# A change to a kernel

A Trainium2 kernel in raw Bass. Each change is traced through the code before it is run; then its result is given, and at the end why.

## The inputs

From the reference program:

~~~python
D_MODEL = 2048
BATCH = 1
SEQ = 1024
DEPTH = 1
CHUNK = 64
HEAD_DIM = 64
N_HEADS = 16
N_KV_HEADS = 2
GROUP = N_HEADS // N_KV_HEADS
ATTN_WIDTH = N_HEADS * HEAD_DIM
KV_WIDTH = N_KV_HEADS * HEAD_DIM
WINDOW = 128
WINDOW_CHUNKS = WINDOW // CHUNK
BAND = WINDOW_CHUNKS * CHUNK
N_BUCKETS = 32
MAX_DISTANCE = 128
CONV_WIDTH = D_MODEL // 2
CONV_K = 3
D_MIX = ATTN_WIDTH + CONV_WIDTH
SPLIT_SIZES = (ATTN_WIDTH, KV_WIDTH, KV_WIDTH, ATTN_WIDTH,
               CONV_WIDTH, CONV_WIDTH, CONV_WIDTH, CONV_WIDTH)
SPLIT_POINTS = tuple(int(s) for s in np.cumsum(SPLIT_SIZES)[:-1])
IN_COLS = int(sum(SPLIT_SIZES))
EPS = 1e-6
NEG = -1e30
kernel_name = "hymba_swa_sink_shortconv_t5bias"
_drawn_inputs = setup_inputs
def setup_inputs(seed: int = 0) -> dict:
    key = jax.random.key(seed)
    ks = jax.random.split(key, 9)
    f32 = jnp.float32
    x = jax.random.normal(ks[0], (BATCH, SEQ, D_MODEL), f32)
    norm_w = 1.0 + 0.02 * jax.random.normal(ks[1], (DEPTH, D_MODEL), f32)
    w_in = jax.random.normal(ks[2], (DEPTH, D_MODEL, IN_COLS), f32) * D_MODEL ** -0.5
    sinks = jax.random.normal(ks[3], (DEPTH, N_HEADS), f32)
    conv_w = jax.random.normal(ks[4], (DEPTH, CONV_K, CONV_WIDTH), f32) * CONV_K ** -0.5
    conv_b = 0.01 * jax.random.normal(ks[5], (DEPTH, CONV_WIDTH), f32)
    w_out = jax.random.normal(ks[6], (DEPTH, D_MIX, D_MODEL), f32) * D_MIX ** -0.5
    rel_bias = 0.5 * jax.random.normal(ks[7], (N_BUCKETS, N_HEADS), f32)
    final_norm_w = 1.0 + 0.02 * jax.random.normal(ks[8], (D_MODEL,), f32)
    return {"x": x, "norm_w": norm_w, "w_in": w_in, "sinks": sinks,
            "conv_w": conv_w, "conv_b": conv_b, "w_out": w_out,
            "rel_bias": rel_bias, "final_norm_w": final_norm_w}
def setup_inputs(seed=0):
    import zlib
    import numpy as np
    out = dict(_drawn_inputs(seed))
    spreads = {}
    factors = {'norm_w': 3.449, 'sinks': 64.0, 'conv_b': 61.587, 'final_norm_w': 8.186, 'rel_bias': 5.706}
    for name, (base, spread) in spreads.items():
        noise = np.random.default_rng([zlib.crc32(name.encode()), seed]).standard_normal(out[name].shape)
        drawn = base * np.exp(spread * noise) if base else spread * noise
        out[name] = __import__('jax').numpy.asarray(drawn.astype(out[name].dtype))
    for name, factor in factors.items():
        out[name] = (out[name] * factor).astype(out[name].dtype)
    return out
~~~

## The kernel

This version passes the check below. Parts that the changes do not touch are left out, as marked.

~~~python
import math
from contextlib import ExitStack
import numpy as np
import concourse.bass as bass
from concourse import mybir
F32 = mybir.dt.float32
F32R = mybir.dt.float32r
ALU = mybir.AluOpType
ACT = mybir.ActivationFunctionType
AX_X = mybir.AxisListType.X
P = 128
D = 2048
S = 1024
CHUNK = 64
HEAD = 64
# ... lines 16 to 21 left out
TAPS = 3
BUCKETS = 32
MAX_DISTANCE = 128
EPS = 1e-6
NEG = -1e30
SCALE = 1.0 / math.sqrt(HEAD)
REL = 192
LB = BAND + 1
N = 512
ST = S // P
KT = D // P
HK = KT // 2
QP = HK // 2
UNITS = S // CHUNK * KVH
GROUPS = CONV // P
# ... lines 37 to 41 left out
GATES, QKV, CONV0, OUT0, OUT1 = 0, 1, 2, 6, 7
BLOCKS = 8
ORDER = [(2, 1, 3, 6, 7, 5, 4)] + [(2, 1, 6, 7, 5, 3, 4)] * 5 + [(1, 2, 3, 6, 7, 5, 4), (2, 1, 6, 7, 5, 3, 4)]
AT = [{p: i for i, p in enumerate(o)} for o in ORDER]
ON_CHIP = (GATES, OUT0)
W_HOME = {1: (0, 0), 2: (0, 1), 3: (0, 1), 6: (0, 0), 7: (0, 0), 5: (1, 0), 4: (1, 1)}
X_HOME = {1: (0, 0), 2: (0, 1), 3: (1, 1), 6: (1, 1), 7: (0, 0), 5: (1, 0), 4: (1, 1)}
WIDE = (4, 5, 4, 4, 4, 4, 4, 4)
LEN = 7 * QP
STEPS = BLOCKS * LEN
# ... lines 52 to 57 stand in the diff
QKV_PARTS = (2, 3, 5, 6)
QKV_STORES = (4, 7, 11, 14)
UNIT0 = CONV0 * LEN + 5
UNIT = 12
def at(b, p, q=0):
    return b * LEN + AT[b][p] * QP + q
def place(n):
    return n // LEN, ORDER[n // LEN][n % LEN // QP], n % QP
def copy_count(b, p, t):
    return sum(3 * w for w in WIDE[:b]) + COPIED[b].index(p) * WIDE[b] + t + 1
def sum_count(b, p, t):
    return sum(4 * w for w in WIDE[:b]) + ADDED[b].index(p) * WIDE[b] + t + 1
def tiles_done(b, p, t):
    return sum(7 * (w - 1) for w in WIDE[:b]) + AT[b][p] * (WIDE[b] - 1) + t + 1
BANK, BANK_BEFORE = {}, {}
def _banks():
    held, free, loose = {}, [0, 1, 2, 3, 4, 5], []
    for b in range(BLOCKS):
# ... lines 76 to 81 left out
        for p in ORDER[b]:
# ... lines 83 to 87 left out
            goes_on = {6: 1, 7: 6}.get(p)
            if p == 3 and b not in ON_CHIP:
                goes_on = 5
            mine = []
            for t in range(WIDE[b]):
                if goes_on:
                    k = BANK[b, goes_on, t]
# ... lines 95 to 100 left out
                BANK[b, p, t] = k
                BANK_BEFORE[b, p, t] = held.get(k)
                held[k] = (b, p, t)
                mine.append(k)
            free += loose
            loose = []
# ... lines 107 to 112 stand in the diff
def x_pair(n):
    return (n + 2) % 4
def _slots():
    holder, loads, stores = {}, {}, {}
    for n in range(STEPS):
        b = n // LEN
# ... lines 119 to 175 left out
def t5_one_hot():
    rel = np.arange(REL) - (BAND - 1)
    n = -rel
    half = BUCKETS // 2
# ... lines 180 to 188 left out
def build(nc, x, norm_w, w_in, sinks, conv_w, conv_b, w_out, rel_bias, final_norm_w, one_hot, out):
    ctx = ExitStack()
    with ctx:
        def sem(name):
            return ctx.enter_context(nc.semaphore(name))
# ... lines 194 to 207 left out
        X = 184 * KB
        x_main = sb("x_main", [P, XH, 2, N], X, F32R)
        x_far = [sb(f"x_far{i}", [P, 2, 2, N], Z + (48 + 8 * i) * KB, F32R) for i in range(2)]
        M = 204 * KB
        ident = sb("ident", [P, P], M)
        cols = sb("cols", [P, (TAPS + 1) * GROUPS + KT], M + 512)
        small = sb("small", [P, 128], M + 704)
        ssq = sb("ssq", [P, ST, 4], M + 1216)
        scratch = sb("scratch", [P, N], M + 1344)
# ... lines 217 to 251 left out
        y_back = [raw[:, 1, 0:HK, :].rearrange("p (t a) c -> p t (a c)", t=4),
                  z[:, 1, 0:HK, :].rearrange("p (t a) c -> p t (a c)", t=4)]
        final_row = raw[:, 0, 0:4, :].rearrange("p a c -> p (a c)")
# ... lines 255 to 263 left out
        y_ssq = small[:, 40:48]
        y_var = small[:, 48:56]
        y_rstd = small[:, 56:64]
        sink_row = small[:, 64:80]
        banks = ctx.enter_context(nc.psum_tensor("banks", [P, 8, N], F32))
# ... lines 269 to 307 left out
        step_done = sem("step_done")
        tile_done = sem("tile_done")
        copy_ready = sem("copy_ready")
        sum_ready = sem("sum_ready")
# ... lines 312 to 354 left out
        y_squared = sem("y_squared")
# ... lines 356 to 358 left out
        y_weighted = sem("y_weighted")
        y_var_ready = sem("y_var_ready")
        y_rstd_ready = sem("y_rstd_ready")
        y_final = sem("y_final")
        y_final_act = sem("y_final_act")
        out_stored = sem("out_stored")
# ... lines 365 to 368 left out
        out_v = out[0].rearrange("(t p) d -> p t d", p=P)
# ... lines 370 to 391 left out
        def wait_raw(engine, b, c, q):
            parts = sum(2 if CONV0 <= i < OUT0 else 1 for i in range(b + 1))
# ... lines 394 to 401 left out
        def _(sp):
# ... lines 403 to 429 left out
            def load_x(n):
                b, p, q = place(n)
                made = GATES if b < OUT0 else OUT0
# ... lines 433 to 485 left out
            def load_qk(u):
# ... lines 487 to 489 left out
                for c in range(2):
                    half = slice(c * HEAD, (c + 1) * HEAD)
# ... lines 492 to 532 left out
            def load_back(h):
                for i in ((1, 2) if h else (0, 3)):
                    sp.wait_ge(y_stored[i], 16)
                if h == 0:
                    sp.wait_ge(w_lo_ready, at(OUT1, 5, QP - 1) + 1)
                sp.dma_start(y_back[h], y_v[:, 4 * h:4 * h + 4, :]).then_inc(y_back_loaded[h], 16)
            def load_final_row():
                sp.wait_ge(w_lo_ready, at(OUT1, 7, 1) + 1)
                sp.dma_start(final_row, bass.AP(tensor=final_norm_w.tensor, offset=0, ap=[[0, P], [1, D]])
                             ).then_inc(final_row_loaded, 16)
            def store_out_1(t):
                sp.wait_ge(y_final, t + 1)
                sp.dma_start(out_v[:, 4 + t, 3 * N:], e[:, 1, t, :]).then_inc(out_stored, 16)
                sp.dma_start(out_v[:, 4 + t, 2 * N:3 * N], e[:, 2, t, :]).then_inc(out_stored, 16)
            def store_out_0(t):
                sp.wait_ge(y_final, 4 + 2 * t + 1)
                sp.dma_start(out_v[:, t, 3 * N:], e[:, 3, t, :]).then_inc(out_stored, 16)
                sp.wait_ge(y_final, 4 + 2 * t + 2)
                sp.dma_start(out_v[:, t, 2 * N:3 * N], e[:, 0, t, :]).then_inc(out_stored, 16)
# ... lines 552 to 586 left out
            for n in range(-3, STEPS):
# ... lines 588 to 593 left out
                for quarter in range(4):
# ... lines 595 to 660 left out
                    elif b == OUT1:
# ... lines 662 to 678 left out
                if n + 2 < STEPS:
                    b, p, q = place(n + 2)
                    if b + 1 < BLOCKS:
                        if p == 3:
                            load_raw(b + 1, 0, QP + q)
                        elif p == 7:
                            load_raw(b + 1, 0, q)
                        elif p == 5:
                            load_raw(b + 1, 1, q)
                        elif p == 4:
# ... lines 689 to 697 stand in the diff
            pool.memset(minus_half, -0.5).then_inc(constants_made, 1)
            pool.wait_ge(constants_made, 1)
            pool.affine_select(out=ident[:, :], in_=ident[:, :], compare_op=ALU.not_equal, fill=1.0, base=0,
                               pattern=[[-1, P]], channel_multiplier=1).then_inc(constants_made, 1)
            pool.wait_ge(constants_made, 2)
            def x_inv_std(tiles, turn):
                pool.wait_ge(x_squared, 7 + 2 * turn)
                pool.wait_ge(cols_ready, 4)
                pool.tensor_tensor(x_var[:, tiles], x_ssq[:, tiles], x_ssq_lo[:, tiles], ALU.add).then_inc(x_var_ready, 1)
                pool.wait_ge(x_var_ready, 2 * turn + 1)
                pool.tensor_scalar(x_var[:, tiles], x_var[:, tiles], 1.0 / D, EPS, ALU.mult, ALU.add
# ... lines 709 to 728 left out
            def more_s1():
                pool.wait_ge(more_loaded[2], 16)
                pool.wait_ge(more_loaded[3], 16)
                pool.tensor_tensor(a21, a21, a22, ALU.add).then_inc(more_s_ready, 1)
            def more_s2():
                pool.wait_ge(more_lo_ready, AT[QKV][1] + 1)
                pool.wait_ge(more_s_ready, 1)
                pool.tensor_tensor(a11, a21, a11, ALU.subtract).then_inc(more_s_ready, 1)
            def more_s4():
                pool.wait_ge(more_lo_ready, AT[QKV][2] + 1)
                pool.wait_ge(more_s_ready, 2)
                pool.tensor_tensor(a12, a12, a11, ALU.subtract).then_inc(more_s_ready, 1)
            def more_s3():
                pool.wait_ge(more_lo_ready, AT[QKV][6] + 1)
                pool.wait_ge(more_s_ready, 3)
                pool.tensor_tensor(a11, a22, a11, ALU.subtract).then_inc(more_s_ready, 1)
            def store_y(i, c, h):
                p = (ORDER[OUT0][1], 5, 5, 4)[i]
                pool.wait_ge(y_begun, 16 * ST)
                pool.wait_ge(sum_ready, sum_count(OUT0, p, 3))
                pool.dma_start(y_v[:, 4 * h:4 * h + 4, c * N:(c + 1) * N], e[:, i, :, :], accum_op=ALU.add
# ... lines 750 to 756 stand in the diff
            for n in range(-2, STEPS):
                for quarter in range(4):
                    if (n, quarter) in VAR_AT:
                        t = VAR_AT[n, quarter]
                        x_inv_std(slice(t, t + 1), TILES1.index(t) + 1)
                    for l in X_LO_AT.get((n, quarter), ()):
# ... lines 763 to 769 left out
                b, p, q = place(n + 2) if n + 2 < STEPS else (BLOCKS, 0, 0)
# ... lines 771 to 780 left out
                for l in (2 * n + 3, 2 * n + 4):
                    if l < 2 * STEPS and l // (2 * LEN) == OUT0:
                        store_x(pool, l // 2, l % 2)
                if n == at(OUT0, 3):
                    store_y(0, 0, 0)
                if n == OUT1 * LEN + 1:
                    pool.wait_ge(step_done, n)
                    store_y(1, 1, 1)
                if n == OUT1 * LEN + 3:
                    pool.wait_ge(step_done, n)
                    store_y(2, 0, 1)
                if n == OUT1 * LEN + 5:
                    pool.wait_ge(step_done, n)
                    store_y(3, 1, 0)
            for i in range(ST):
                y_inv_std(i)
        @block.scalar
        def _(act):
            def w_hi(n):
# ... lines 800 to 811 left out
                if n >= NW:
                    act.wait_ge(step_done, n - NW + 1)
                k = h * HK + 2 * q
                act.activation(w_ring[:, n % NW, :, 0, :], raw[:, c, k:k + 2, :], ACT.Copy).then_inc(w_hi_ready, 1)
            def x_hi(n, i):
# ... lines 817 to 819 left out
                made = 0 if b == GATES else 1
# ... lines 821 to 827 left out
                elif p == 6:
                    act.wait_ge(t2_ready, QP * made + q + 1)
                elif p == 7:
                    act.wait_ge(t3_ready, QP * made + q + 1)
                elif p == 5:
                    act.wait_ge(t1_ready, t1_count(b, q))
                else:
                    act.wait_ge(t4_ready, QP * made + q + 1)
                for was, j in X_BEFORE[n, i]:
                    act.wait_ge(step_done, was + 1)
                    if was // LEN in ON_CHIP and not is_parted(was):
                        act.wait_ge(x_stored[was // LEN == OUT0][S_TURN[was, j][0]], S_TURN[was, j][1])
                act.activation(x_halves(n)[i][:, 0, :], z[:, h, kt16, :], ACT.Copy).then_inc(x_hi_ready, 1)
            def square_x0(c, t):
# ... lines 842 to 846 left out
                act.activation(square, x_cols[c][:, t, :], ACT.Square,
                               accum_out=(x_ssq if c else x_ssq_lo)[:, t:t + 1]).then_inc(x_squared, 1)
            def square_x(t):
                i = TILES1.index(t)
                act.wait_ge(x_part_loaded[(1, 2, 0, 5)[t - 4]], 32 if t == 7 else 48)
                for c in range(2):
                    act.wait_ge(x_squared, 7 + 2 * i + c)
                    act.activation(square, x_tile[t][c], ACT.Square,
                                   accum_out=(x_ssq if c else x_ssq_lo)[:, t:t + 1]).then_inc(x_squared, 1)
            def scale_x_lo(t):
                act.wait_ge(x_rstd_ready, 1 + TILES1.index(t) + 1)
                act.activation(x_tile[t][0], x_tile[t][0], ACT.Copy, scale=x_rstd[:, t:t + 1]).then_inc(x_scaled_lo, 1)
            def scale_x_hi(t):
                act.wait_ge(x_rstd_ready, 1 + TILES1.index(t) + 1)
                act.activation(x_tile[t][1], x_tile[t][1], ACT.Copy, scale=x_rstd[:, t:t + 1]).then_inc(x_scaled_hi, 1)
# ... lines 862 to 866 left out
            def park_hi(j):
# ... lines 868 to 873 left out
                act.wait_ge(x_lo_ready, x_index(at(GATES, 5, j // 2), j % 2) + 1)
                act.activation(z[:, 1, j, :].bitcast(F32R), z[:, 0, HK + j, :], ACT.Copy).then_inc(park_hi_ready, 1)
            def copy_out(b, p, t):
# ... lines 877 to 910 left out
                if t < WIDE[b] - 1:
                    act.wait_ge(tile_done, tiles_done(b, p, t))
                else:
                    act.wait_ge(step_done, at(b, p, QP - 1) + 1)
                act.activation(e_tile(b, to, t), banks[:, BANK[b, p, t], :], ACT.Copy).then_inc(copy_ready, 1)
            def tanh_gate(i, half):
                to = (1, 0, 0, 0)[i]
                p = (ORDER[GATES][1], 5, 5, 4)[i]
                act.wait_ge(sum_ready, sum_count(GATES, p, 3))
# ... lines 920 to 945 left out
            def qkv_hi(i):
# ... lines 947 to 953 left out
                if QKV_KEYS[i]:
                    act.activation(stage_more[:, :].bitcast(F32R), e_more[:, i, :], ACT.Copy).then_inc(qkv_hi_ready, 1)
            def exp_logits(u):
# ... lines 957 to 959 left out
                for j in range(PAIRS):
                    op = act.activation(probs[:, j, :], logits[u % 2][:, j, :], ACT.Exp, bias=row_min[:, j:j + 1],
                                        scale=-1.0, accum_out=row_sum[:, j:j + 1])
# ... lines 963 to 967 left out
            def turn_p(u):
                act.wait_ge(probs_turned, u + 1)
                act.activation(pt_hi[:, :], pt_ps, ACT.Copy).then_inc(pt_hi_ready, 1)
# ... lines 971 to 976 left out
            def tanh_conv(b, h):
                if h:
                    act.wait_ge(sum_ready, sum_count(b, 5, 3))
                    act.wait_ge(conv_step, conv_count(b, 1))
                    act.activation(e[:, 0, 0:2, :], e[:, 1, 2:4, :], ACT.Tanh, scale=0.5).then_inc(conv_tanh, 1)
                else:
                    act.wait_ge(sum_ready, sum_count(b, 4, 3))
                    act.wait_ge(conv_step, conv_count(b, 8))
                    act.activation(e[:, 2, 0:2, :], e[:, 3, 2:4, :], ACT.Tanh, scale=0.5).then_inc(conv_tanh, 1)
            def square_y(r, i, t):
                c, h = ((0, 0), (1, 1), (0, 1), (1, 0))[i]
                if i < 2:
                    act.wait_ge(resid_added[i], t // 2 + 1)
                elif i == 2:
                    act.wait_ge(sum_ready, sum_count(OUT1, 3, t))
                else:
                    act.wait_ge(sum_ready, sum_count(OUT1, 4, t))
                if r > 0:
                    act.wait_ge(y_squared, r)
                act.activation(scratch[:, :], e[:, i, t, :], ACT.Square, accum_out=ssq[:, 4 * h + t, c:c + 1]
                               ).then_inc(y_squared, 1)
            def square_back(r, h, t):
                act.wait_ge(y_back_loaded[h], 16)
                act.wait_ge(y_squared, r)
                act.activation(square_dump, y_back[h][:, t, :], ACT.Square, accum_out=ssq[:, 4 * h + t, 2:3]
                               ).then_inc(y_squared, 1)
            def scale_back(h, t):
                act.wait_ge(y_rstd_ready, 4 * (1 - h) + t + 1)
                act.wait_ge(y_weighted, (4 if h else 8) + t + 1)
                act.activation(y_back[h][:, t, :], y_back[h][:, t, :], ACT.Copy, scale=y_rstd[:, 4 * h + t:4 * h + t + 1]
                               ).then_inc(y_final_act, 1)
            def store_back(h, t):
                act.wait_ge(y_final_act, 4 * (1 - h) + t + 1)
                act.dma_start(out_v[:, 4 * h + t, 0:2 * N], y_back[h][:, t, :]).then_inc(out_stored, 16)
# ... lines 1011 to 1023 left out
            for n in range(STEPS):
                b, p, q = place(n)
                i = AT[b][p]
                for quarter in range(4):
# ... lines 1028 to 1098 left out
                    if b == OUT1:
                        if i == 2 and q == 3:
                            square_y(quarter, 0, quarter)
# ... lines 1102 to 1105 left out
                        if (i, q) == (5, 2):
                            square_y(12 + quarter, 1, quarter)
                        if (i, q) == (5, 3) and quarter >= 2:
                            square_y(14 + quarter, 2, quarter - 2)
                        if (i, q) == (6, 0) and quarter in (1, 2):
                            square_y(17 + quarter, 2, quarter + 1)
                        if (i, q) == (6, 1) and quarter < 2:
                            scale_back(1, quarter)
                        if (i, q) == (6, 2) and quarter < 2:
                            scale_back(1, 2 + quarter)
# ... lines 1116 to 1125 stand in the diff
                b, p, q = place(n)
                c, h = W_HOME[p]
                k = h * HK + 2 * q
                dve.wait_ge(w_hi_ready, n + 1)
                dve.tensor_tensor(w_ring[:, n % NW, :, 1, :], raw[:, c, k:k + 2, :], w_ring[:, n % NW, :, 0, :],
                                  ALU.subtract).then_inc(w_lo_ready, 1)
            def x_lo(n, i):
                b, p, q = place(n)
                h, k = X_HOME[p]
                half = x_halves(n)[i]
                dve.wait_ge(x_hi_ready, x_index(n, i) + 1)
                dve.tensor_tensor(half[:, 1, :], z[:, h, k * HK + 2 * q + i, :], half[:, 0, :], ALU.subtract
                                  ).then_inc(x_lo_ready, 1)
            def place_0(k):
                i = ORDER0.index(k)
                dve.wait_ge(x0_turned, i + 1)
                if k >= HK:
                    dve.tensor_scalar(z[:, 0, k, :], banks[:, BANK0[k], :], norm_col[:, k:k + 1], None, ALU.mult
                                      ).then_inc(x0_placed, 1)
                else:
                    dve.wait_ge(factors_ready, 1)
                    dve.scalar_tensor_tensor(out=z[:, 0, k, :], in0=banks[:, BANK0[k], :], scalar=norm_col[:, k:k + 1],
                                             in1=factor_row, op0=ALU.mult, op1=ALU.mult).then_inc(x0_placed, 1)
            def square_last_low():
                for i in (3, 4):
                    dve.wait_ge(x_part_loaded[i], 16)
                dve.tensor_tensor(squares, x_cols[0][:, 3, :], x_cols[0][:, 3, :], ALU.mult).then_inc(cols_ready, 1)
                dve.wait_ge(cols_ready, 3)
                dve.tensor_reduce(x_ssq_lo[:, 3:4], squares, AX_X, ALU.add).then_inc(cols_ready, 1)
            def take_p2(t):
                dve.wait_ge(factors_ready, 1)
                if t < 3:
                    dve.wait_ge(tile_done, tiles_done(GATES, 2, t))
                else:
                    dve.wait_ge(step_done, at(GATES, 2, QP - 1) + 1)
# ... lines 1161 to 1163 left out
                dve.tensor_tensor(e[:, 0, t, :], banks[:, BANK[GATES, 2, t], :], factor_row, ALU.mult
                                  ).then_inc(copy_ready, 1)
            def t1_from_turn(k):
                dve.wait_ge(x1_turned, k + 1 if k < 4 else HK)
                dve.wait_ge(x0_placed, KT)
                dve.scalar_tensor_tensor(out=z[:, 1, k, :], in0=banks[:, BANK1[k % 4], :], scalar=norm_col[:, k:k + 1],
                                         in1=z[:, 0, k, :], op0=ALU.mult, op1=ALU.subtract).then_inc(t1_ready, 1)
# ... lines 1171 to 1176 left out
            def park_lo(j):
                dve.wait_ge(park_hi_ready, j + 1)
                if j < STAGED:
                    dve.tensor_tensor(park_stage[j][:, 1, :].bitcast(F32R), z[:, 0, HK + j, :], park_stage[j][:, 0, :],
                                      ALU.subtract).then_inc(park_lo_ready, 1)
# ... lines 1182 to 1185 left out
            def s1(b, q):
# ... lines 1187 to 1189 left out
                dve.tensor_tensor(raw[:, 1, k, :], raw[:, 1, k, :], raw[:, 1, high, :], ALU.add).then_inc(s1_ready, 1)
            def s2(b, q):
                k = slice(2 * q, 2 * q + 2)
                dve.wait_ge(w_lo_ready, at(b, 1, q) + 1)
                dve.wait_ge(s1_ready, QP * b + q + 1)
                dve.tensor_tensor(raw[:, 0, k, :], raw[:, 1, k, :], raw[:, 0, k, :], ALU.subtract).then_inc(s2_ready, 1)
            def s4(b, q):
                k, high = slice(2 * q, 2 * q + 2), slice(HK + 2 * q, HK + 2 * q + 2)
                dve.wait_ge(w_lo_ready, at(b, 2, q) + 1)
                dve.wait_ge(s2_ready, QP * b + q + 1)
                dve.tensor_tensor(raw[:, 0, high, :], raw[:, 0, high, :], raw[:, 0, k, :], ALU.subtract).then_inc(s4_ready, 1)
            def s3(b, q):
                k, high = slice(2 * q, 2 * q + 2), slice(HK + 2 * q, HK + 2 * q + 2)
                dve.wait_ge(w_lo_ready, at(b, 6, q) + 1)
                dve.wait_ge(s4_ready, QP * b + q + 1)
                dve.tensor_tensor(raw[:, 0, k, :], raw[:, 1, high, :], raw[:, 0, k, :], ALU.subtract).then_inc(s3_ready, 1)
            def t1(b, q):
                k = slice(2 * q, 2 * q + 2)
                dve.wait_ge(mix_loaded[q], 16)
                dve.wait_ge(mix_loaded[8 + q], 16)
                dve.tensor_tensor(z[:, 1, k, :], z[:, 1, k, :], z[:, 0, k, :], ALU.subtract).then_inc(t1_ready, 1)
            def t2(b, q):
                k, high = slice(2 * q, 2 * q + 2), slice(HK + 2 * q, HK + 2 * q + 2)
                dve.wait_ge(x_lo_ready, x_index(at(b, 3, q), 1) + 1)
                dve.wait_ge(t1_ready, t1_count(b, q))
                dve.tensor_tensor(z[:, 1, high, :], z[:, 1, high, :], z[:, 1, k, :], ALU.subtract).then_inc(t2_ready, 1)
            def t3(b, q):
                k, high = slice(2 * q, 2 * q + 2), slice(HK + 2 * q, HK + 2 * q + 2)
                dve.wait_ge(x_lo_ready, x_index(at(b, 1, q), 1) + 1)
                dve.wait_ge(t2_ready, (QP if b == OUT0 else 0) + q + 1)
                dve.tensor_tensor(z[:, 0, k, :], z[:, 1, high, :], z[:, 0, k, :], ALU.subtract).then_inc(t3_ready, 1)
            def t4(b, q):
                high = slice(HK + 2 * q, HK + 2 * q + 2)
                dve.wait_ge(x_lo_ready, x_index(at(b, 6, q), 1) + 1)
# ... lines 1224 to 1226 left out
                dve.tensor_tensor(z[:, 1, high, :], z[:, 1, high, :], z[:, 0, high, :], ALU.subtract).then_inc(t4_ready, 1)
            def sums(b, p, t):
                if t == 0 and p == 5:
                    if b == QKV:
                        dve.wait_ge(gate_stored[1], 16)
                    elif b == CONV0:
                        dve.wait_ge(qkv_stored, 16 * QKV_STORES[1])
                    elif CONV0 < b <= OUT0:
# ... lines 1235 to 1243 stand in the diff
                ps = banks[:, BANK[b, p, t], :]
                e0, e1, e2, e3 = (e_tile(b, i, t) for i in range(4))
                if p in (1, 2):
                    dve.wait_ge(copy_ready, copy_count(b, ORDER[b][0], t))
                    dve.tensor_tensor(e0, e0, ps, ALU.add).then_inc(sum_ready, 1)
                elif p == 6:
                    dve.wait_ge(copy_ready, copy_count(b, 3, t))
                    dve.tensor_tensor(e2, e2, ps, ALU.add).then_inc(sum_ready, 1)
                elif p == 5 and b in ON_CHIP:
                    dve.wait_ge(copy_ready, copy_count(b, 7, t))
                    dve.tensor_tensor(e1, e3, ps, ALU.add)
                    dve.wait_ge(sum_ready, sum_count(b, 6, t))
                    dve.tensor_tensor(e2, e2, ps, ALU.add).then_inc(sum_ready, 1)
                elif p == 5:
                    dve.wait_ge(copy_ready, copy_count(b, 7, t))
                    dve.tensor_tensor(e1, e3, ps, ALU.add).then_inc(sum_ready, 1)
                elif p == 3:
                    dve.wait_ge(copy_ready, copy_count(b, 6, t))
                    if b == OUT1:
                        dve.wait_ge(resid_added[2], t // 2 + 1)
                    dve.tensor_tensor(e2, e2, ps, ALU.add).then_inc(sum_ready, 1)
                else:
                    dve.wait_ge(sum_ready, sum_count(b, 5, t))
                    if b == OUT1:
                        dve.wait_ge(resid_added[3], 2)
                    dve.tensor_tensor(e3, e3, ps, ALU.subtract).then_inc(sum_ready, 1)
            def silu_gate(i, half):
                at_tanh = (1, 0, 0, 0)[i]
                pair = slice(2 * half, 2 * half + 2)
                dve.wait_ge(gate_tanh, 2 * i + half + 1)
                dve.scalar_tensor_tensor(out=e[:, i, pair, :], in0=e[:, at_tanh, pair, :], scalar=1.0,
                                         in1=e[:, i, pair, :], op0=ALU.add, op1=ALU.mult).then_inc(gate_ready, 1)
            def more_lo(p):
# ... lines 1277 to 1279 left out
                dve.tensor_tensor(xw[:, i % 2, 1, :, :], x_raw[:, c, h * HK:(h + 1) * HK, :], xw[:, i % 2, 0, :, :],
                                  ALU.subtract).then_inc(more_lo_ready, 1)
# ... lines 1282 to 1288 left out
            def relative_table():
                dve.wait_ge(step_done, LEN)
# ... lines 1291 to 1293 left out
                dve.tensor_scalar(rel_tab, banks[0:HEADS, 6, 0:REL], -1.0, None, ALU.mult).then_inc(rel_copied, 1)
            def attention_setup():
                dve.wait_ge(qkv_stored, 16 * QKV_STORES[3])
                dve.wait_ge(step_done, CONV0 * LEN)
# ... lines 1298 to 1300 left out
                for kv in range(KVH):
                    for par in range(2):
                        rows = slice(par * CHUNK, (par + 1) * CHUNK)
                        sink = sink_row[rows, :].rearrange("p (v j a) -> p v j a", v=KVH, a=2)[:, kv, :, par]
                        dve.tensor_scalar(logits[kv][rows, :, BAND], sink, -1.0, None, ALU.mult).then_inc(edges_written, 1)
                dve.memset(u_buf[:, :, 0:2], 0.0).then_inc(edges_written, 1)
            def shift_logits(u):
# ... lines 1308 to 1314 left out
                dve.scalar_tensor_tensor(out=logits[kv][:, :, lo:BAND], in0=logit_ps[:, :, 1, lo:],
                                         scalar=-SCALE, in1=bias[:, kv * PAIRS:(kv + 1) * PAIRS, lo:],
                                         op0=ALU.mult, op1=ALU.add).then_inc(logits_read, 1)
                dve.wait_ge(logits_read, u * 2 + 1)
                dve.scalar_tensor_tensor(out=logits[kv][:, :, lo:BAND], in0=logit_ps[:, :, 0, lo:],
                                         scalar=-SCALE, in1=logits[kv][:, :, lo:BAND],
                                         op0=ALU.mult, op1=ALU.add).then_inc(logits_read, 1)
# ... lines 1322 to 1326 left out
                dve.tensor_reduce(row_min, logits[kv][:, :, :], AX_X, ALU.min).then_inc(min_ready, 1)
# ... lines 1328 to 1334 left out
            def turn_v_lo(chunk):
                dve.wait_ge(v_hi_ready, chunk + 1)
                dve.tensor_tensor(v_cur[:, :, 1, :], v_ps[:, 0:P].rearrange("p (h d) -> p h d", h=KVH), v_cur[:, :, 0, :],
                                  ALU.subtract).then_inc(v_ready, 1)
            def turn_p_lo(u):
                dve.wait_ge(pt_hi_ready, u + 1)
                dve.tensor_tensor(pt_lo[:, :], pt_ps, pt_hi[:, :], ALU.subtract).then_inc(pt_lo_ready, 1)
            def gate_output(u):
# ... lines 1343 to 1351 left out
                dve.scalar_tensor_tensor(out=o_mix[:, :, :], in0=o_mix[:, :, :], scalar=0.5, in1=g_cur[:, :, :],
                                         op0=ALU.mult, op1=ALU.mult).then_inc(o_ready, 1)
            def conv_u(b, h):
# ... lines 1355 to 1357 left out
                dve.wait_ge(sum_ready, sum_count(b, 3 if h else 1, 3))
                dve.tensor_tensor(u_buf[:, :, 2 + h * N:2 + (h + 1) * N], e[:, src, 2:4, :], e[:, src, 0:2, :], ALU.mult
                                  ).then_inc(conv_step, 1)
            def conv_taps(b, h, taps_now):
                first = 9 if h else 2
                for tap in taps_now:
                    for g in range(2):
                        i = first + 2 * (2 - tap) + g
                        dve.wait_ge(conv_step, conv_count(b, first - 1 if tap == 2 else i - 2))
# ... lines 1367 to 1369 left out
                        if tap == 2:
                            dve.tensor_scalar(y, u, taps[:, 2, col:col + 1], taps[:, 3, col:col + 1],
                                              ALU.mult, ALU.add).then_inc(conv_step, 1)
                        else:
                            dve.scalar_tensor_tensor(out=y, in0=u, scalar=taps[:, tap, col:col + 1], in1=y,
                                                     op0=ALU.mult, op1=ALU.add).then_inc(conv_step, 1)
            def conv_mix(b, h):
# ... lines 1377 to 1383 left out
                dve.scalar_tensor_tensor(out=mix, in0=y_buf[:, :, h * N:(h + 1) * N], scalar=0.5, in1=mix,
                                         op0=ALU.mult, op1=ALU.mult).then_inc(conv_step, 1)
                dve.wait_ge(conv_step, conv_count(b, i + 1))
                dve.tensor_tensor(mix, mix, gate, ALU.mult).then_inc(conv_step, 1)
            def add_resid(i, half):
                pair = slice(2 * half, 2 * half + 2)
                dve.wait_ge(resid_loaded[i], 16)
                if i == 2:
                    dve.wait_ge(copy_ready, copy_count(OUT1, 6, 2 * half + 1))
                else:
                    dve.wait_ge(sum_ready, sum_count(OUT1, (ORDER[OUT1][1], 5, 3, 5)[i], 2 * half + 1))
                dve.tensor_tensor(e[:, i, pair, :], e[:, i, pair, :], resid[i][:, pair, :], ALU.add
                                  ).then_inc(resid_added[i], 1)
            def weight_y(t):
                dve.wait_ge(final_row_loaded, 16)
                dve.wait_ge(y_squared, 4)
                dve.tensor_tensor(e[:, 0, t, :], e[:, 0, t, :], final_row[:, 2 * N:3 * N], ALU.mult
                                  ).then_inc(y_weighted, 1)
            def weight_back(h, t):
                dve.wait_ge(final_row_loaded, 16)
                dve.wait_ge(y_squared, (4 if h else 8) + t + 1)
                dve.tensor_tensor(y_back[h][:, t, :], y_back[h][:, t, :], final_row[:, 0:2 * N], ALU.mult
                                  ).then_inc(y_weighted, 1)
            def y_variance(i):
                tile = (4 + i) % 8
                dve.wait_ge(y_squared, 17 + i)
                dve.tensor_reduce(y_ssq[:, tile:tile + 1], ssq[:, tile, 0:3], AX_X, ALU.add).then_inc(y_var_ready, 1)
                dve.wait_ge(y_var_ready, 2 * i + 1)
                dve.tensor_scalar(y_var[:, tile:tile + 1], y_ssq[:, tile:tile + 1], 1.0 / D, EPS, ALU.mult, ALU.add
                                  ).then_inc(y_var_ready, 1)
            def finish_1(t):
                rstd = y_rstd[:, 4 + t:5 + t]
                dve.wait_ge(y_rstd_ready, t + 1)
                dve.scalar_tensor_tensor(out=e[:, 1, t, :], in0=e[:, 1, t, :], scalar=rstd,
                                         in1=final_row[:, 3 * N:], op0=ALU.mult, op1=ALU.mult)
                dve.scalar_tensor_tensor(out=e[:, 2, t, :], in0=e[:, 2, t, :], scalar=rstd,
                                         in1=final_row[:, 2 * N:3 * N], op0=ALU.mult, op1=ALU.mult).then_inc(y_final, 1)
            def finish_0(t):
                rstd = y_rstd[:, t:t + 1]
                dve.wait_ge(y_rstd_ready, 4 + t + 1)
# ... lines 1424 to 1429 stand in the diff
            place_0(8)
            place_0(9)
            w_lo(0)
            x_lo(0, 0)
            x_lo(0, 1)
            dve.wait_ge(rows_turned, 2)
            dve.tensor_copy(cols[:, 0:(TAPS + 1) * GROUPS], banks[:, 7, KT:KT + (TAPS + 1) * GROUPS]).then_inc(cols_ready, 1)
# ... lines 1437 to 1441 left out
            for n in range(STEPS):
                b, p, q = place(n)
                i = AT[b][p]
                for quarter in range(4):
                    if q == QP - 1 and quarter > 0 and p in ADDED[b] and not (b == OUT1 and p == 4):
                        sums(b, p, quarter - 1)
                    if quarter == 0 and n > 0 and q == 0:
                        was_b, was_p, _ = place(n - 1)
                        if was_p in ADDED[was_b]:
                            for t in range(3, WIDE[was_b]):
                                sums(was_b, was_p, t)
                    if (n, quarter) == FACTORS_AT:
                        dve.wait_ge(factors_turned, 1)
                        dve.tensor_copy(factor_row, banks[:, FACTOR_BANK, :]).then_inc(factors_ready, 1)
# ... lines 1456 to 1466 left out
                    if quarter == 0:
                        l = 2 * n + 3
                        if X_TABLED <= l < 2 * STEPS and l // (2 * LEN) in ON_CHIP:
# ... lines 1470 to 1569 left out
                    if b == OUT1:
# ... lines 1571 to 1588 left out
                        if (i, q, quarter) == (6, 0, 1):
                            y_variance(0)
                            y_variance(1)
                        if (i, q, quarter) == (6, 0, 3):
                            finish_1(0)
                            finish_1(1)
                        if (i, q, quarter) == (6, 1, 0):
                            y_variance(2)
# ... lines 1597 to 1606 stand in the diff
                i = ORDER0.index(k)
                part = 3 + k // 4 if k < HK else min((k - HK) // 2, 2)
                pe.wait_ge(x_part_loaded[part], 16)
                bank = BANK0[k]
                had = [j for j in ORDER0[:i] if BANK0[j] == bank]
                if k == 11:
# ... lines 1613 to 1617 left out
                for t in range(4):
                    op = pe.transpose(banks[:, bank, t * P:(t + 1) * P], x_cols[k // HK][:, t, k % HK * P:(k % HK + 1) * P],
                                      ident[:, :])
                op.then_inc(x0_turned, 1)
            def turn_rows():
# ... lines 1623 to 1625 left out
                pe.transpose(banks[:, 7, KT:KT + rows], setup_rows[0:rows, :], ident[0:rows, 0:rows]).then_inc(rows_turned, 1)
            def turn_factors():
                pe.wait_ge(x_rstd_ready, 1)
                pe.wait_ge(x0_placed, HK)
                for t in range(4):
                    op = pe.matmul(banks[:, FACTOR_BANK, t * P:(t + 1) * P], x_rstd[:, t:t + 1].to_broadcast([P, P]),
                                   ident[:, :], start=True, stop=True)
                op.then_inc(factors_turned, 1)
            def turn_x1(k):
                bank = BANK1[k % 4]
# ... lines 1636 to 1643 left out
                elif bank < 4:
                    pe.wait_ge(copy_ready, copy_count(GATES, 2, bank))
                else:
                    pe.wait_ge(x0_placed, KT - (7 - bank))
                for t in range(4, 8):
                    op = pe.transpose(banks[:, bank, (t - 4) * P:(t - 3) * P], x_tile[t][k // HK][:, k % HK * P:(k % HK + 1) * P],
                                      ident[:, :])
                op.then_inc(x1_turned, 1)
            def wait_bank(b, p, t):
# ... lines 1653 to 1656 left out
                if was is None:
# ... lines 1658 to 1660 left out
                    pe.wait_ge(copy_ready, copy_count(*was))
                else:
                    pe.wait_ge(sum_ready, sum_count(*was))
                if b == OUT0 and p in (1, 2):
                    pe.wait_ge(o_summed, UNITS)
                    pe.wait_ge(pt_lo_ready, UNITS)
# ... lines 1667 to 1681 stand in the diff
                        left, right = xw[:, AT[b][p] % 2, wi, kt, :], a[:, xi, :]
# ... lines 1683 to 1688 stand in the diff
                if b in ON_CHIP:
                    pe.wait_ge(x_lo_ready, x_index(n, 1) + 1)
                else:
                    pe.wait_ge(x_loaded[x_pair(n)], X_TURN[n])
                if b == QKV and q == 0:
                    pe.wait_ge(more_lo_ready, AT[b][p] + 1)
            def queries_by_keys(u):
                pe.wait_ge(qk_loaded, u * 64 + 64)
                if u == 0:
                    pe.wait_ge(rel_copied, 2)
                    pe.wait_ge(sum_ready, sum_count(QKV, 4, 4))
# ... lines 1700 to 1716 left out
            def probs_by_values(u):
# ... lines 1718 to 1722 left out
                pe.matmul(banks[:, 5, :], v_pair, pt_hi[:, :], start=True, stop=False)
                pe.matmul(banks[:, 5, :], v_pair, pt_lo[:, :], start=False, stop=True).then_inc(pv_done, 1)
            def extras(n, quarter):
# ... lines 1726 to 1731 left out
                if (n, quarter) == (QKV * LEN + 6, 0):
                    pe.wait_ge(rel_loaded, 48)
                    pe.wait_ge(sum_ready, sum_count(GATES, 4, 3))
                    pe.matmul(banks[0:HEADS, 6, 0:REL], rel_rows, hot_rows, start=True, stop=True
# ... lines 1736 to 1747 left out
            first = (TAPS + 1) * GROUPS
            pe.transpose(banks[:, 7, 0:KT], setup_rows[first:, :], ident[first:first + KT, first:first + KT]
# ... lines 1750 to 1756 left out
            for t in range(4):
                product(GATES, 2, 0, t, 0, (0,))
# ... lines 1759 to 1762 left out
            for t in range(4):
                product(GATES, 2, 0, t, 0, (2,))
            pe.wait_ge(x_lo_ready, 1)
            for t in range(4):
                product(GATES, 2, 0, t, 0, (1,))
            for n in range(STEPS - TAIL):
                b, p, q = place(n)
                for t in range(WIDE[b]):
                    if t < 4:
                        extras(n, t)
                    if t == 0:
# ... lines 1774 to 1792 stand in the diff
    import concourse.bacc as _bacc
    from concourse import mybir as _mybir
    from concourse.bass_utils import run_bass_kernel_spmd as _run
    nc = _bacc.Bacc("TRN2", target_bir_lowering=False, num_devices=1)
    given = {name: _np.ascontiguousarray(inputs[name]) for name in _INS}
# ... lines 1798 to 1802 left out
    args.append(nc.dram_tensor("out_0_dram", (1, S, D), F32, kind="ExternalOutput").ap())
# ... lines 1804 to 1806 left out
~~~

## The check

Each version is built for the chip and then run in the instruction-level simulator with its race detector on. The run must end, and the outputs must be finite and agree with the reference within bounds. A version can fail by a data race, a semaphore race, a deadlock, NaN or inf, wrong values, a read of memory that it has not written, or a refusal by the build. The simulator fills memory that was never written with NaN and refuses most reads of bytes that still belong to an earlier tile. The race detector takes semaphore waits and drains, with what follows from them, as order. Queue order serves between TensorE's matmuls and transposes, except in the row-tile case below; on another engine it does not order a compute instruction's write after an earlier compute instruction's read, whatever the distance. It also counts as data races, when nothing orders them, two engines on one PSUM bank and 32-partition quadrant, reads included; two matmuls from different row tiles of one tiling mode into one bank and quadrant; and two Pool instructions in which different Q7 cores both read or both write the same 16 partitions, the cores being counted from each operand's start partition. A wait on an engine's compute instruction covers its earlier compute instructions. Most reads of SBUF or PSUM bytes last written under another tensor's name are refused, padding included.

## Change 1, to the kernel above

~~~diff
--- before.py
+++ after.py
@@ -52,6 +52,7 @@
 NW = 3
 XH = 5
 TAIL = 3
+HALVES = (slice(0, N // 2), slice(N // 2, N))
 COPIED = [(o[0], 3, 7) if b in ON_CHIP else (o[0], 6, 7) for b, o in enumerate(ORDER)]
 ADDED = [(o[1], 6, 5, 4) if b in ON_CHIP else (o[1], 5, 3, 4) for b, o in enumerate(ORDER)]
 QKV_KEYS = (True, False, True, False)
@@ -107,6 +108,7 @@
             if not (p in (1, 6) or (p == 5 and b not in ON_CHIP)):
                 loose = mine
 _banks()
+LAST_BANKS = (BANK[OUT1, 4, 3], BANK[OUT1, 3, 0])
 def is_parted(n):
     return n < QP
 X_PLACE, X_BEFORE, X_TURN, S_TURN = {}, {}, {}, {}
@@ -689,9 +691,15 @@
                             load_raw(b + 1, 1, QP + q)
             for t in range(4):
                 store_out_1(t)
-            for t in range(4):
+            for t in range(3):
                 store_out_0(t)
-            sp.wait_ge(out_stored, 16 * 3 * ST)
+            sp.wait_ge(y_final, 4 + 7)
+            sp.dma_start(out_v[:, 3, 2 * N:3 * N], e[:, 0, 3, :]).then_inc(out_stored, 16)
+            sp.wait_ge(y_final_act, 8)
+            sp.dma_start(out_v[:, 3, 0:N], y_back[0][:, 3, 0:N]).then_inc(out_stored, 16)
+            sp.wait_ge(y_final, 4 + 8)
+            sp.dma_start(out_v[:, 3, 3 * N:], e[:, 3, 3, :]).then_inc(out_stored, 16)
+            sp.wait_ge(out_stored, 16 * (3 * ST + 1))
         @block.gpsimd
         def _(pool):
             pool.memset(ident[:, :], 0.0).then_inc(constants_made, 1)
@@ -750,7 +758,7 @@
                                ).then_inc(y_stored[i], 16)
             def y_inv_std(i):
                 tile = (4 + i) % 8
-                pool.wait_ge(y_var_ready, 2 * i + 2)
+                pool.wait_ge(y_var_ready, (2 * i + 2, 7 + i, 15)[(i > 3) + (i > 6)])
                 pool.tensor_tensor(y_rstd[:, tile:tile + 1], y_var[:, tile:tile + 1], minus_half[:, 0:1], ALU.pow
                                    ).then_inc(y_rstd_ready, 1)
             x_inv_std(slice(0, 4), 0)
@@ -1116,10 +1124,25 @@
                         if (i, q) == (6, 2) and quarter >= 2:
                             store_back(1, 2 * quarter - 4)
                             store_back(1, 2 * quarter - 3)
-            for t in range(4):
-                square_y(20 + t, 3, t)
+            def square_last(r, t, c, at):
+                act.wait_ge(sum_ready, sum_count(OUT1, 4, t) + (1 if at == 1 and t == 3 else 0))
+                act.wait_ge(y_squared, r)
+                act.activation(scratch[:, c], e[:, 3, t, c], ACT.Square, scale=1.0 / math.sqrt(D),
+                               accum_out=ssq[:, t, at:at + 1]).then_inc(y_squared, 1)
+            for t in range(3):
+                square_last(20 + t, t, slice(0, N), 1)
+                if t == 2:
+                    square_last(23, 3, HALVES[0], 3)
                 scale_back(0, t)
                 store_back(0, t)
+            square_last(24, 3, HALVES[1], 1)
+            act.wait_ge(y_rstd_ready, 8)
+            act.wait_ge(y_weighted, 12)
+            for c in range(2):
+                act.activation(y_back[0][:, 3, c * N:(c + 1) * N], y_back[0][:, 3, c * N:(c + 1) * N], ACT.Copy,
+                               scale=y_rstd[:, 3:4]).then_inc(y_final_act, 1)
+            act.wait_ge(y_final_act, 9)
+            act.dma_start(out_v[:, 3, N:2 * N], y_back[0][:, 3, N:2 * N]).then_inc(out_stored, 16)
         @block.vector
         def _(dve):
             def w_lo(n):
@@ -1235,9 +1258,7 @@
                         dve.wait_ge(conv_stored[1], 16 * (b - CONV0))
                     elif b == OUT1:
                         dve.wait_ge(y_stored[1], 16)
-                if b == OUT1 and p == 4 and t == 3:
-                    dve.wait_ge(step_done, STEPS - TAIL + 1)
-                elif t < WIDE[b] - 1:
+                if t < WIDE[b] - 1:
                     dve.wait_ge(tile_done, tiles_done(b, p, t))
                 else:
                     dve.wait_ge(step_done, at(b, p, QP - 1) + 1)
@@ -1424,6 +1445,12 @@
                 dve.scalar_tensor_tensor(out=e[:, 3, t, :], in0=e[:, 3, t, :], scalar=rstd,
                                          in1=final_row[:, 3 * N:], op0=ALU.mult, op1=ALU.mult).then_inc(y_final, 1)
                 dve.tensor_scalar(e[:, 0, t, :], e[:, 0, t, :], rstd, None, ALU.mult).then_inc(y_final, 1)
+            def finish_last():
+                rstd = y_rstd[:, 3:4]
+                dve.wait_ge(y_rstd_ready, 8)
+                dve.tensor_scalar(e[:, 0, 3, :], e[:, 0, 3, :], rstd, None, ALU.mult).then_inc(y_final, 1)
+                dve.scalar_tensor_tensor(out=e[:, 3, 3, :], in0=e[:, 3, 3, :], scalar=rstd,
+                                         in1=final_row[:, 3 * N:], op0=ALU.mult, op1=ALU.mult).then_inc(y_final, 1)
             dve.wait_ge(rows_turned, 1)
             dve.tensor_copy(norm_col, banks[:, 7, 0:KT]).then_inc(cols_ready, 1)
             dve.wait_ge(cols_ready, 1)
@@ -1597,10 +1624,33 @@
                             y_variance(3)
                         if (i, q) == (6, 1) and quarter >= 2:
                             finish_1(quarter)
-            for t in range(4):
+            def last_sum(half):
+                if half:
+                    dve.wait_ge(step_done, STEPS - TAIL + 1)
+                else:
+                    dve.wait_ge(tile_done, tiles_done(OUT1, 4, 2) + 1)
+                    dve.wait_ge(sum_ready, sum_count(OUT1, 5, 3))
+                c = HALVES[half]
+                dve.tensor_tensor(e[:, 3, 3, c], e[:, 3, 3, c], banks[:, LAST_BANKS[half], 0:N // 2], ALU.subtract
+                                  ).then_inc(sum_ready, 1)
+            dve.wait_ge(y_squared, 12)
+            dve.tensor_reduce(y_ssq[:, 0:4], ssq[:, 0:4, 0:3:2], AX_X, ALU.add).then_inc(y_var_ready, 1)
+            dve.wait_ge(y_var_ready, 9)
+            dve.tensor_scalar(y_var[:, 0:4], y_ssq[:, 0:4], 1.0 / D, EPS, ALU.mult, ALU.add).then_inc(y_var_ready, 1)
+            def last_variance(t, at, squared, made):
+                dve.wait_ge(y_squared, squared)
+                dve.wait_ge(y_var_ready, made)
+                dve.tensor_tensor(y_var[:, t:t + 1], y_var[:, t:t + 1], ssq[:, t, at:at + 1], ALU.add).then_inc(y_var_ready, 1)
+            for t in range(3):
                 sums(OUT1, 4, t)
-                y_variance(4 + t)
+                last_variance(t, 1, 21 + t, 10 + t)
+                if t == 2:
+                    last_sum(0)
                 finish_0(t)
+            last_variance(3, 3, 24, 13)
+            last_sum(1)
+            last_variance(3, 1, 25, 14)
+            finish_last()
         @block.tensor
         def _(pe):
             def turn_x0(k):
@@ -1667,15 +1717,15 @@
             def warm(count):
                 for _ in range(count):
                     pe.matmul(banks[:, BANK[GATES, 2, 0], 0:P], ident[:, :], ident[:, :], start=True, stop=True)
-            def product(b, p, kt, t, n, parts=(0, 1, 2)):
-                bank = banks[:, BANK[b, p, t], :]
+            def product(b, p, kt, t, n, parts=(0, 1, 2), cols=slice(0, N), bank=None):
+                bank = banks[:, BANK[b, p, t], :] if bank is None else bank
                 w, a = w_ring[:, n % NW, kt % 2, :, :], x_halves(n)[kt % 2]
                 goes_on = p in (6, 7) or (p == 3 and b not in ON_CHIP)
                 first = kt == 0 and not goes_on
                 for i in parts:
                     wi, xi = ((0, 0), (0, 1), (1, 0))[i]
                     if b >= OUT0:
-                        left, right = a[:, xi, t * P:(t + 1) * P], w[:, wi, :]
+                        left, right = a[:, xi, t * P:(t + 1) * P], w[:, wi, cols]
                     elif t < 4:
                         left, right = w[:, wi, t * P:(t + 1) * P], a[:, xi, :]
                     else:
@@ -1683,6 +1733,10 @@
                     op = pe.matmul(bank, left, right, start=(first and i == 0), stop=(kt == HK - 1 and i == 2),
                                    skip_group_check=goes_on)
                 return op
+            def last_product(half, kt, n):
+                if half and kt == 0:
+                    pe.wait_ge(sum_ready, sum_count(OUT1, 3, 0))
+                return product(OUT1, 4, kt, 3, n, cols=HALVES[half], bank=banks[:, LAST_BANKS[half], 0:N // 2])
             def wait_operands(n):
                 b, p, q = place(n)
                 pe.wait_ge(w_lo_ready, n + 1)
@@ -1774,19 +1828,25 @@
                         wait_operands(n)
                     if q == 0:
                         wait_bank(b, p, t)
-                    for kt in ((2 * q, 2 * q + 1) if n > 0 else (1,)):
-                        op = product(b, p, kt, t, n)
+                    if (b, p, t) == (OUT1, 4, 3):
+                        for half in range(2):
+                            for kt in (0, 1):
+                                op = last_product(half, kt, n)
+                    else:
+                        for kt in ((2 * q, 2 * q + 1) if n > 0 else (1,)):
+                            op = product(b, p, kt, t, n)
                     if q == QP - 1 and t < WIDE[b] - 1:
                         op.then_inc(tile_done, 1)
                 op.then_inc(step_done, 1)
             for t in range(4):
-                for n in range(STEPS - TAIL, STEPS):
-                    q = place(n)[2]
-                    if t == 0:
-                        wait_operands(n)
-                    for kt in (2 * q, 2 * q + 1):
-                        op = product(OUT1, 4, kt, t, n)
-                op.then_inc(tile_done if t < 3 else step_done, 1)
+                for half in range(2 if t == 3 else 1):
+                    for n in range(STEPS - TAIL, STEPS):
+                        q = place(n)[2]
+                        if t == 0:
+                            wait_operands(n)
+                        for kt in (2 * q, 2 * q + 1):
+                            op = product(OUT1, 4, kt, t, n) if t < 3 else last_product(half, kt, n)
+                    op.then_inc(step_done if half else tile_done, 1)
 _INS = ["x", "norm_w", "w_in", "sinks", "conv_w", "conv_b", "w_out", "rel_bias", "final_norm_w"]
 def kernel(**inputs):
     import numpy as _np
~~~

### Trace

1. The hunks in order.
- Constants: `HALVES` = columns 0:256 and 256:512. `LAST_BANKS` = the banks of (OUT1,4,3) and (OUT1,3,0).
- SP: tiles 0-2 stored as before. Tile 3 gets e0, `y_back` low half and e3, and the final wait becomes 16*25.
- Pool: new `y_var_ready` thresholds in `y_inv_std`.
- ACT: `square_last` replaces `square_y` for i=3, the scaling of tile 3 of `y_back` is split in two, and ACT issues one extra half store.
- DVE `sums`: the special case for (OUT1,4,3) goes. `finish_last` is added.
- DVE tail: `last_sum`, one early reduce and `last_variance`.
- PE: `product` takes `cols` and `bank`. `last_product` is added, and both the main loop at (OUT1,4,3) and the tail loop split tile 3 by halves.

2. PE order. KT=16, HK=8, QP=4, TAIL=3. The main loop ends at n=STEPS-4, which is (OUT1,4,q=0). There t=3 runs half 0 with kt 0,1, then half 1 with kt 0,1, and the last op increments `step_done` to STEPS-3. In the tail, t=0..2 run kt 2..7 and t=3 runs kt 2..7 for half 0, then for half 1. Each half gets kt 0..7 once, with start at kt 0 part 0 and stop at kt 7 part 2. Operand shapes are left [128,128], right `w[:, wi, cols]` [128,256] and output `[:, 0:256]`, which agree.

3. Counts from PE. `tile_done` gets one for each of t=0,1,2 and one for half 0; `step_done` gets one, reaching STEPS-TAIL+1. `last_sum(0)` waits `tiles_done(OUT1, 4, 2) + 1`, which is exactly the half-0 increment. `last_sum(1)` waits `STEPS - TAIL + 1`, the final one. Does anyone need more `step_done`? `w_hi(STEPS-1)` needs STEPS-3, given by the main loop after both halves have used that slot. The ring's three slots then hold the last three steps, so rereading them for half 1 is sound.

4. Is the second bank free? Half 1 writes the bank of (OUT1,3,0) from step STEPS-4 on. Its last reader is `sums(OUT1,3,0)`, and `last_product` waits `sum_count(OUT1, 3, 0)` at kt 0. But does a tile of product 4 own that bank too? Order of OUT1 is 2,1,6,7,5,3,4, and 3 continues in the banks of 5. With eight banks: 2 takes set A, 1 takes B and holds it through 6 and 7, 5 takes A and holds it through 3, and 4 takes B. Then (3,0) is in A and disjoint from all four tiles of 4. With only six or seven banks, product 4 would draw on the freed banks of 3 and could collide. The lines that alter `free` per block (76-81) are left out. The printed wait in `wait_bank` on `o_summed` and `pt_lo_ready` for OUT0, p in (1,2), shows attention banks coming back to the products there. Banks 5, 6 and 7 serving attention and tables would bring the total to eight. The printed lines show no collision; this stays the weakest point.

5. Bank conflicts. While PE writes half 1, DVE's `last_sum(0)` reads the other bank, completed at the half-0 increment. `last_sum(1)` reads after PE's last instruction. At step STEPS-4, DVE may still read (3,1..3), which lie in other banks than (3,0). The two halves' start flags clear has_written bits only in their own 2 KiB bank, as the Trainium skill's PSUM page states. Nothing is lost across halves.

6. `sum_ready`. Let B be the count before product 4's sums. `sums` t=0..2 gives B+1..B+3, `last_sum(0)` B+4, `last_sum(1)` B+5. `sum_count(OUT1,4,3)` is B+4. `square_last` for half 0 (at=3) waits B+4, and for half 1 (at=1, t=3) waits B+5. Both match. `last_sum` lacks the `resid_added[3]` wait of `sums`, but `sums(OUT1,4,0)` on the same engine already waited for value 2, which includes the pair 2:4. The `sum_count(OUT1, 5, 3)` wait covers the earlier read of e3.

7. `y_squared`. Before the tail it is 20: four for i=0, eight for back, four for i=1, four for i=2. The tail makes 21, 22, 23 for tiles 0-2, 24 for tile 3 half 0 and 25 for half 1. Each call's r is 20,21,22,23,24, so every reuse of `scratch` is waited for. `last_variance` waits 21,22,23, then 24 for column 3 and 25 for column 1. The columns agree: the accumulations land in `ssq[:, t, 1]` and `ssq[:, 3, 3]`.

8. The early reduce waits 12, which covers i=0 (column 0) and all of `square_back` (column 2). `0:3:2` picks columns 0 and 2, shape [128,4,2], into [128,4]. No unwritten column is read. Column 3 is read only for tile 3. Value: sum/D + EPS plus squares scaled by 1/sqrt(D), whose square is 1/D; the formula is the old one.

9. `y_var_ready`: 8 after four `y_variance`; reduce 9, scalar 10, then 11,12,13,14,15. DVE waits 9,10,11,12,13,14 before each read, so same-engine reads after writes are fenced. Pool: i=4 waits 11, i=5 12, i=6 13, i=7 index 2, so 15. Tile 3 is not read by Pool at 14, when half its last square is missing.

10. Cycle test at the end. DVE: sums(2), wait `y_squared` 23, `last_sum(0)`, `finish_0(2)` waiting rstd 7. ACT reaches its 23rd square after scaling tile 1 (rstd 6, from 12), then waits B+4 for the next. DVE gets 23 without B+4, so it proceeds to `last_sum(0)`, and ACT follows. Pool gives rstd 7 from 13. After that 24, B+5, 25, 15 and rstd 8 follow in turn. No cycle forms.

11. Finish and stores. `finish_last` waits rstd 8, which follows `y_squared` 25, so ACT's reads of e3 are over; DVE's own sums and `weight_y(3)` precede the awaited DVE increment. `y_final`: 4+6=10, then e0 makes 11 and e3 12. SP waits 4+7 for e0 and 4+8 for e3, so the swapped order agrees. `y_final_act`: 4+3=7, then 8 and 9; SP takes 0:N at 8 and ACT takes N:2N at 9.

12. ACT's in-place scaling follows `y_weighted` 12 (4+4+4), itself after `y_squared` 12, so the old square read is ordered. Stores: 8 from store_out_1, 6 from store_out_0, 3 more on SP, 7 from store_back and 1 half on ACT = 25. The final wait is 16*25, so nothing hangs and every output column of tile 3 is written once: 0:N, N:2N, 2N:3N, 3N:.

13. Weighing: every count closes. The riskiest access is the half-1 product into the bank of (OUT1,3,0), closed by `pe.wait_ge(sum_ready, sum_count(OUT1, 3, 0))` provided product 4 owns none of that bank, which the returning attention banks support. A pass is forecast.

Verdict before the run: it passes the check (chance of passing: 85 in 100).

### Result

The version passed the check. It also gave the right result on a Trainium2 chip.

## Why change 1 passed

A near version failed with a data race:

~~~text
PsumBankConflict: PSUM bank conflict (core 0): DVE READ(banks) and the earlier PE WRITE(banks) both use PSUM bank 1, partitions 0-31, and nothing orders them: the earlier instruction is PE instruction #6040 and engine DVE is only synchronized with PE instructions through #6022.
Prior Instruction I-13809 :  PE Matmult out=[dt.float32@banks_set+768:[[4096, 128], [1, 256]]] in=[dt.float32r@w_ring_52_set+3840:[[6144, 128], [1, 256]], dt.float32r@x_main_53_set+3456:[[5120, 128], [1, 128]]] start_tensor_calc=False stop_tensor_calc=False tile_size=(128, 128) tile_position=(0, 0)  update:S[step_done]++1
[cut]
~~~

From that version to this one:

~~~diff
--- before.py
+++ after.py
@@ -109,4 +109,5 @@
                 loose = mine
 _banks()
+LAST_BANKS = (BANK[OUT1, 4, 3], BANK[OUT1, 3, 0])
 def is_parted(n):
     return n < QP
@@ -1631,5 +1632,5 @@
                     dve.wait_ge(sum_ready, sum_count(OUT1, 5, 3))
                 c = HALVES[half]
-                dve.tensor_tensor(e[:, 3, 3, c], e[:, 3, 3, c], banks[:, BANK[OUT1, 4, 3], c], ALU.subtract
+                dve.tensor_tensor(e[:, 3, 3, c], e[:, 3, 3, c], banks[:, LAST_BANKS[half], 0:N // 2], ALU.subtract
                                   ).then_inc(sum_ready, 1)
             dve.wait_ge(y_squared, 12)
@@ -1717,6 +1718,6 @@
                 for _ in range(count):
                     pe.matmul(banks[:, BANK[GATES, 2, 0], 0:P], ident[:, :], ident[:, :], start=True, stop=True)
-            def product(b, p, kt, t, n, parts=(0, 1, 2), cols=slice(0, N)):
-                bank = banks[:, BANK[b, p, t], cols]
+            def product(b, p, kt, t, n, parts=(0, 1, 2), cols=slice(0, N), bank=None):
+                bank = banks[:, BANK[b, p, t], :] if bank is None else bank
                 w, a = w_ring[:, n % NW, kt % 2, :, :], x_halves(n)[kt % 2]
                 goes_on = p in (6, 7) or (p == 3 and b not in ON_CHIP)
@@ -1730,7 +1731,11 @@
                     else:
                         left, right = xw[:, AT[b][p] % 2, wi, kt, :], a[:, xi, :]
-                    op = pe.matmul(bank, left, right, start=(first and i == 0), stop=(kt == (1 if (b, p, t) == (OUT1, 4, 3) else HK - 1) and i == 2),
-                                   skip_group_check=goes_on or cols.stop - cols.start < N)
+                    op = pe.matmul(bank, left, right, start=(first and i == 0), stop=(kt == HK - 1 and i == 2),
+                                   skip_group_check=goes_on)
                 return op
+            def last_product(half, kt, n):
+                if half and kt == 0:
+                    pe.wait_ge(sum_ready, sum_count(OUT1, 3, 0))
+                return product(OUT1, 4, kt, 3, n, cols=HALVES[half], bank=banks[:, LAST_BANKS[half], 0:N // 2])
             def wait_operands(n):
                 b, p, q = place(n)
@@ -1824,6 +1829,11 @@
                     if q == 0:
                         wait_bank(b, p, t)
-                    for kt in ((2 * q, 2 * q + 1) if n > 0 else (1,)):
-                        op = product(b, p, kt, t, n)
+                    if (b, p, t) == (OUT1, 4, 3):
+                        for half in range(2):
+                            for kt in (0, 1):
+                                op = last_product(half, kt, n)
+                    else:
+                        for kt in ((2 * q, 2 * q + 1) if n > 0 else (1,)):
+                            op = product(b, p, kt, t, n)
                     if q == QP - 1 and t < WIDE[b] - 1:
                         op.then_inc(tile_done, 1)
@@ -1836,5 +1846,5 @@
                             wait_operands(n)
                         for kt in (2 * q, 2 * q + 1):
-                            op = product(OUT1, 4, kt, t, n, cols=HALVES[half] if t == 3 else slice(0, N))
+                            op = product(OUT1, 4, kt, t, n) if t < 3 else last_product(half, kt, n)
                     op.then_inc(step_done if half else tile_done, 1)
 _INS = ["x", "norm_w", "w_in", "sinks", "conv_w", "conv_b", "w_out", "rel_bias", "final_norm_w"]
~~~

The place most easily broken is `last_sum(0)`, which reads a PSUM result while PE is still issuing the other half of tile 3. Its wait, `tile_done, tiles_done(OUT1, 4, 2) + 1`, covers PE's matmuls only through half 0's last one. In the tail, half 1 is 3 steps x 2 kt x 3 parts = 18 matmuls. The near version's message shows this gap: DVE was synchronized through #6022, while the conflicting write was #6040, 18 later, the one that updates `step_done`. Its output starts at element 768 = 512 + 256, the upper columns of bank 1. There both halves used `BANK[OUT1, 4, 3]`. Disjoint columns do not help: the message names bank and partitions, and the Trainium skill's PSUM page says two engines on one bank and quadrant collide even at other addresses.

What keeps this version right is `LAST_BANKS = (BANK[OUT1, 4, 3], BANK[OUT1, 3, 0])`, used by both `last_product` and `last_sum`, so DVE's early read and PE's half-1 writes are in different banks. The borrowed bank still held product 3's tile 0; `pe.wait_ge(sum_ready, sum_count(OUT1, 3, 0))` puts its DVE read before half 1's first write. The second half is read only after `step_done` reaches `STEPS - TAIL + 1`.

The trace in hindsight. The forecast was right. Step 5 decided it: `last_sum(0)` reads one bank while PE writes the other; step 4 supplied the wait that frees the borrowed bank. The counts in steps 3 and 6 to 12 recount correctly, including 25 output stores.

Step 4's "With only six or seven banks, product 4 would draw on the freed banks of 3" follows by count, since product 3 holds four banks and product 4 needs four, but the printed lines do not show the draw. Product 3's banks go to `loose`, and `free += loose` stands after product 4 has chosen its tiles. Whether left-out lines draw on `loose` is unseen. Step 4 also inferred its bank sets from left-out allocator lines, and step 7's order of the `square_back` calls rests partly on such lines. The simulator pass settles both doubts for this version; the correct chip result is reported separately.

To carry over. When a PSUM tile's work is split so that one half is read while TensorE still writes the other, check that the halves lie in different banks, not merely different columns, and that the borrowed bank's last reader is waited for before its first new write.
